# A change to a kernel

A Trainium2 kernel in Tile for eight cores. Each change is traced through the code before it is run; then its result is given, and at the end why.

## The inputs

From the reference program:

~~~python
D_MODEL = 1024
BATCH = 1
SEQ = 512
DEPTH = 1
HEAD_DIM = 64
D_MIX = D_MODEL
D_MOBA = D_MIX // 2
D_RET = D_MIX - D_MOBA
N_HEADS_MOBA = D_MOBA // HEAD_DIM
N_HEADS_RET = D_RET // HEAD_DIM
N_PROJ = 3 * D_MOBA + 4 * D_RET
MOBA_BLOCK = 256
MOBA_TOPK = 3
Q_BLOCK = 128
RET_CHUNK = 256
REL_BUCKETS = 32
REL_MAX_DIST = 128
ROPE_BASE = 10000.0
D_FF = ((8 * D_MODEL // 3 + 255) // 256) * 256
CONV_WIDTH = 3
EPS = 1e-6
NEG = -1e30
kernel_name = 'hybrid_moba_retention_block'
_drawn_inputs = setup_float32
def setup_float32(seed: int = 0) -> dict:
    key = jax.random.key(0)
    ks = jax.random.split(key, 12)
    L = DEPTH
    def nrm(k, shape, scale):
        return jax.random.normal(k, shape, jnp.float32) * scale
    return {
        'x': nrm(ks[0], (BATCH, SEQ, D_MODEL), 1.0),
        'norm_mix_pre': 1.0 + nrm(ks[1], (L, D_MODEL), 0.05),
        'w_in': nrm(ks[2], (L, D_MODEL, N_PROJ), D_MODEL ** -0.5),
        'rel_bias': nrm(ks[3], (REL_BUCKETS, N_HEADS_MOBA), 0.5),
        'w_out': nrm(ks[4], (L, D_MIX, D_MODEL), D_MIX ** -0.5),
        'norm_mix_post': 1.0 + nrm(ks[5], (L, D_MODEL), 0.05),
        'norm_ffn_pre': 1.0 + nrm(ks[6], (L, D_MODEL), 0.05),
        'w_up': nrm(ks[7], (L, D_MODEL, 2 * D_FF), D_MODEL ** -0.5),
        'conv_w': nrm(ks[8], (L, CONV_WIDTH, 2 * D_FF), CONV_WIDTH ** -0.5),
        'conv_b': nrm(ks[9], (L, 2 * D_FF), 0.02),
        'w_down': nrm(ks[10], (L, D_FF, D_MODEL), D_FF ** -0.5),
        'norm_ffn_post': 1.0 + nrm(ks[11], (L, D_MODEL), 0.05),
    }
def setup_float32(seed=0):
    import zlib
    import numpy as np
    out = dict(_drawn_inputs(seed))
    spreads = {}
    factors = {'conv_b': 3.396}
    for name, (base, spread) in spreads.items():
        noise = np.random.default_rng([zlib.crc32(name.encode()), seed]).standard_normal(out[name].shape)
        drawn = base * np.exp(spread * noise) if base else spread * noise
        out[name] = __import__('jax').numpy.asarray(drawn.astype(out[name].dtype))
    for name, factor in factors.items():
        out[name] = (out[name] * factor).astype(out[name].dtype)
    return out
def setup_inputs():
    return {k: jnp.asarray(v).astype(jnp.bfloat16) for k, v in setup_float32(0).items()}
~~~

## The kernel

This version passes the check below.

~~~python
import math
import ml_dtypes
import numpy as np
import concourse.bass as bass
from concourse import mybir
A = mybir.AluOpType
F = mybir.ActivationFunctionType
AX = mybir.AxisListType
BF = mybir.dt.bfloat16
F32 = mybir.dt.float32
E = mybir.EngineType
GROUPS = [list(range(8))]
EPS = 1e-6
MT = (128, 128, 96)
def input_shard_spec():
    return {"rel_bias": (None, ("core_a", "core_b", "hbm"))}
def _consts():
    bf = ml_dtypes.bfloat16
    n = np.arange(512)
    nf = np.maximum(n, 1).astype(np.float32)
    large = 16 + (np.log(nf / np.float32(16)) / np.float32(math.log(8.0)) * np.float32(16)).astype(np.int32)
    bucket = np.where(n < 16, n, np.minimum(large, 31))
    onehot = np.zeros((33, 640), np.float32)
    for u in range(640):
        onehot[bucket[511 - u] if u <= 511 else 32, u] = 1.0
    inv = np.float32(10000.0) ** (-np.arange(0, 64, 2, dtype=np.float32) / np.float32(64))
    ang = np.arange(512, dtype=np.float32)[None, :] * inv[:, None].astype(np.float32)
    cos, sin = np.cos(ang).astype(np.float64), np.sin(ang).astype(np.float64)
    tab = np.zeros((8, 128, 1024))
    for h in range(8):
        lg = math.log(1.0 - 2.0 ** (-5.0 - h))
        qd = np.exp((n - 256) * lg)[None, :]
        kd = np.exp((256 - n) * lg)[None, :] / 8
        tab[h, :, :512] = np.concatenate([cos * qd, cos * qd, cos * kd, cos * kd], 0)
        tab[h, :, 512:] = np.concatenate([sin * qd, sin * qd, sin * kd, sin * kd], 0)
    rot = np.zeros((128, 128), np.float32)
    for b in (0, 64):
        for m in range(32):
            rot[b + m + 32, b + m] = -1.0
            rot[b + m, b + m + 32] = 1.0
    ident = np.eye(128, dtype=np.float32)
    flip = ident[::-1].copy()
    p = np.arange(128)
    mask = (p[None, :] >= p[:, None]).astype(np.float32)
    quad = (p[:, None] % 32 == p[None, :] % 32).astype(np.float32)
    sel = (np.arange(4)[:, None] == p[None, :] // 32).astype(np.float32)
    mats = np.concatenate([ident, flip, rot, mask], 1)
    return mats.astype(bf), onehot.astype(bf), tab.astype(bf), quad, sel.astype(bf)
def kernel(tc, ins, outs):
    nc = tc.nc
    out = outs[0]
    x = ins["x"][0]
    w_in, w_out, w_up, w_down = ins["w_in"][0], ins["w_out"][0], ins["w_up"][0], ins["w_down"][0]
    mats_np, onehot_np, tab_np, quad_np, sel_np = _consts()
    mats_d = nc.inline_tensor(mats_np, name="mats")
    onehot_d = nc.inline_tensor(onehot_np, name="onehot")
    tab_d = nc.inline_tensor(tab_np, name="tabs")
    quad_d = nc.inline_tensor(quad_np, name="quadm")
    sel_d = nc.inline_tensor(sel_np, name="selm")
    r_dram = nc.dram_tensor("r_scratch", [640], BF)
    pid = nc.sync.partition_id()
    pidg = nc.gpsimd.partition_id()
    with tc.sbuf_pool(name="sb", bufs=1) as sb, tc.psum_pool(name="pt", bufs=2) as ppt, tc.psum_pool(name="pm", bufs=6) as ppm:
        def S(shape, dt, name):
            return sb.tile(shape, dt, name=name)
        def MM():
            return ppm.tile([128, 512], F32, name="mm")
        def TP():
            return ppt.tile([128, 1024], BF, name="tp")
        def load(eng, dst, s):
            eng.dma_start(out=dst, in_=s)
        bulk = []
        def bulk_load(dst, s):
            d = nc.sync.dma_start(out=dst, in_=s)
            if len(bulk) >= 3:
                tc.add_manual_dep(d.ins, bulk[-3].ins.name, mybir.DependencyInfo(mybir.DependencyClass.Sync, mybir.DependencyReason.SCHED_ONLY))
            bulk.append(d)
        start = tc.manual_schedule(engines={E.PE, E.Activation, E.DVE, E.SP})
        start.__enter__()
        mats = S([128, 512], BF, "mats")
        nc.scalar.dma_start(out=mats[:], in_=mats_d[:])
        nc.scalar.preload_act_table_set("natural_log_exp_and_others")
        ident, flip, rot, cmask = (mats[:, 128 * i:128 * i + 128] for i in range(4))
        wz = S([128, 512], BF, "wz")
        nc.vector.memset(wz[:], 0.0)
        rb = S([33, 1], BF, "rb")
        nc.vector.memset(rb[:], -1e30)
        eps = S([128, 1], F32, "eps")
        nc.vector.memset(eps[:], EPS)
        oneh = S([33, 640], BF, "oneh")
        nc.gpsimd.dma_start(out=oneh[:], in_=onehot_d[:])
        prow = S([8, 128], BF, "prow")
        xs = []
        for i in range(4):
            t = S([128, 1024], BF, f"xs{i}")
            load(nc.sync, t[:], x[i * 128:(i + 1) * 128, :])
            xs.append(t)
            if i == 0:
                load(nc.sync, prow[:], ins["norm_mix_pre"][0].rearrange("(k p) -> k p", p=128))
            if i == 1:
                load(nc.sync, rb[0:32, :], ins["rel_bias"][:, :])
        win = S([128, 8, 7, 64], BF, "win")
        wiv = w_in.rearrange("(k p) (g c) -> p k g c", p=128, c=512)
        for k in range(8):
            load(nc.sync, win[:, k], wiv[:, k, :, bass.ds(pid * 64, 64)])
        tab = S([128, 1024], BF, "tab")
        load(nc.sync, tab[:], tab_d[:][bass.ds(pid, 1)].rearrange("o p f -> (o p) f"))
        hb = S([128, 512], BF, "hb")
        base = r_dram[:]
        hb_src = bass.AP(base.tensor, base.offset, [[1, 128], [1, 512]])
        def rsqrt(dst, src, tmp):
            nc.scalar.activation(tmp, src, F.Ln, bias=eps[:])
            nc.scalar.activation(dst, tmp, F.Exp, scale=-0.5)
        def warm(n, ps=None):
            ps = MM() if ps is None else ps
            for _ in range(n):
                nc.tensor.matmul(ps[:], lhsT=wz[:, 0:128], rhs=wz[:], start=True, stop=True)
        warm(6)
        pc = TP()
        nc.tensor.transpose(pc[:, 0:8], prow[:], ident[0:8, 0:8])
        gcol = S([128, 16], F32, "gcol")
        nc.vector.tensor_copy(out=gcol[:, 0:8], in_=pc[:, 0:8])
        gb = S([128, 8, 128], BF, "gb")
        nc.gpsimd.tensor_copy(out=gb[:], in_=gcol[:, 0:8].unsqueeze(2).to_broadcast([128, 8, 128]))
        quad = S([128, 128], F32, "quad")
        load(nc.gpsimd, quad[:], quad_d[:])
        sel = S([4, 128], BF, "sel")
        load(nc.gpsimd, sel[:], sel_d[:])
        gp = S([4, 2, 256], BF, "gp")
        load(nc.gpsimd, gp[:, 0], ins["norm_mix_post"][0].rearrange("(q c) -> q c", q=4))
        load(nc.gpsimd, gp[:, 1], ins["norm_ffn_post"][0].rearrange("(q c) -> q c", q=4))
        xres = S([128, 2, 256], BF, "xres")
        xv = x.rearrange("(h s) (q c) -> q s h c", h=2, q=4)
        for q in range(4):
            load(nc.gpsimd, xres[32 * q:32 * q + 32], xv[q][bass.ds(pidg * 32, 32)])
        prow2 = S([8, 128], BF, "prow2")
        load(nc.gpsimd, prow2[:], ins["norm_ffn_pre"][0].rearrange("(k p) -> k p", p=128))
        cwrow = S([4, 2, 352], BF, "cwrow")
        cwv = ins["conv_w"][0].rearrange("j (g n) -> j g n", g=2)
        cbv = ins["conv_b"].rearrange("j (g n) -> j g n", g=2)
        load(nc.gpsimd, cwrow[0:3], cwv[:, :, bass.ds(pidg * 352, 352)])
        load(nc.gpsimd, cwrow[3:4], cbv[:, :, bass.ds(pidg * 352, 352)])
        hT0 = S([128, 8, 512], BF, "hT0")
        ssq = S([128, 4], F32, "ssq")
        lnv = S([128, 4], F32, "lnv")
        rstd = S([128, 4], F32, "rstd")
        junk = S([128, 1024], BF, "junk")
        def norm_x(h):
            for i in (2 * h, 2 * h + 1):
                nc.scalar.activation(junk[:], xs[i][:], F.Square, scale=1.0 / 32, accum_out=ssq[:, i:i + 1])
            rsqrt(rstd[:, 2 * h:2 * h + 2], ssq[:, 2 * h:2 * h + 2], lnv[:, 2 * h:2 * h + 2])
            for i in (2 * h, 2 * h + 1):
                nc.vector.tensor_scalar(out=xs[i][:], in0=xs[i][:], scalar1=rstd[:, i:i + 1], scalar2=None, op0=A.mult)
        def trans_x(*tiles):
            for i in tiles:
                tp = TP()
                for k in range(8):
                    nc.tensor.transpose(tp[:, k * 128:(k + 1) * 128], xs[i][:, k * 128:(k + 1) * 128], ident)
                nc.vector.tensor_tensor(out=hT0[:, :, i * 128:(i + 1) * 128], in0=tp[:].rearrange("p (k s) -> p k s", k=8), in1=gb[:], op=A.mult)
        Tp = [None, None]
        VG = [None, None]
        def proj(h, ks):
            if Tp[h] is None:
                Tp[h], VG[h] = MM(), MM()
            hs_ = slice(256 * h, 256 * h + 256)
            for k in ks:
                st, sp = k == 0, k == 7
                nc.tensor.matmul(Tp[h][:, 256:512], lhsT=win[:, k, 3:5, :], rhs=hT0[:, k, hs_], start=st, stop=sp, skip_group_check=True)
                nc.tensor.matmul(Tp[h][:, 0:256], lhsT=win[:, k, 0:2, :], rhs=hT0[:, k, hs_], start=False, stop=sp, skip_group_check=True)
                for ii in range(2):
                    i = 2 * h + ii
                    lh = hT0[:, k, i * 128:(i + 1) * 128]
                    nc.tensor.matmul(VG[h][:, ii * 192:ii * 192 + 64], lhsT=lh, rhs=win[:, k, 2, :], start=st and ii == 0, stop=sp, skip_group_check=True)
                    nc.tensor.matmul(VG[h][:, ii * 192 + 64:ii * 192 + 192], lhsT=lh, rhs=win[:, k, 5:7, :], start=False, stop=sp, skip_group_check=True)
        qm, km = S([64, 512], BF, "qm"), S([64, 512], BF, "km")
        qr, kr = S([64, 512], BF, "qr"), S([64, 512], BF, "kr")
        vv = S([128, 4, 128], BF, "vv")
        mx, sm, ri = S([128, 4], F32, "mx"), S([128, 4], F32, "sm"), S([128, 4], F32, "ri")
        st6, mv = S([128, 4, 6], F32, "st6"), S([128, 4, 2], F32, "mv")
        lny, ry = S([128, 4], F32, "lny"), S([128, 4], F32, "ry")
        sil = S([128, 4, 64], F32, "sil")
        yn = S([128, 4, 64], F32, "yn")
        yR = [S([128, 8, 32], BF, f"yR{h}") for h in range(2)]
        a_mark = {}
        def scores(sp, c0, i, start):
            n = 128 * (i + 1)
            nc.tensor.matmul(sp[:, c0:c0 + n], lhsT=flip, rhs=hb[:, 512 - n:512], start=start, stop=False, skip_group_check=True)
            nc.tensor.matmul(sp[:, c0:c0 + n], lhsT=qm[:, i * 128:(i + 1) * 128], rhs=km[:, 0:n], start=False, stop=True, skip_group_check=True)
            return sp[:, c0:c0 + n]
        def softmax(i, s):
            n = 128 * (i + 1)
            nc.vector.tensor_reduce(out=mx[:, i:i + 1], in_=s, axis=AX.X, op=A.max, negate=True)
            P = S([128, n], BF, f"P{i}")
            nc.scalar.activation(P[:], s, F.Exp, bias=mx[:, i:i + 1], accum_out=sm[:, i:i + 1])
            return P
        def transP(i, P, eng):
            n = 128 * (i + 1)
            tp = TP()
            for j in range(i + 1):
                a_mark[f"PT{i // 2}"] = nc.tensor.transpose(tp[:, j * 128:(j + 1) * 128], P[:, j * 128:(j + 1) * 128], ident)
            PT = S([128, n], BF, f"PT{i}")
            if eng == "a":
                nc.scalar.activation(PT[:], tp[:, 0:n], F.Copy)
            else:
                nc.vector.tensor_copy(out=PT[:], in_=tp[:, 0:n])
            return PT
        def attention(h):
            hs_ = slice(256 * h, 256 * h + 256)
            i0, i2 = 2 * h, slice(2 * h, 2 * h + 2)
            T, V = Tp[h], VG[h]
            V3 = V[:, 0:384].rearrange("p (i c) -> p i c", i=2)
            raw = S([128, 256], BF, f"raw{h}")
            nc.scalar.activation(raw[:], T[:, 256:512], F.Copy)
            nc.scalar.activation(qm[:, hs_], T[0:64, 0:256], F.Copy, scale=0.125)
            yield "evac"
            m1, m2 = S([128, 256], BF, f"m1{h}"), S([128, 256], BF, f"m2{h}")
            nc.vector.tensor_tensor(out=m1[:], in0=raw[:], in1=tab[:, 256 * h:256 * h + 256], op=A.mult)
            sw = MM()
            nc.tensor.matmul(sw[:, 0:256], lhsT=rot, rhs=raw[:], start=True, stop=True)
            nc.vector.tensor_tensor(out=m2[:], in0=sw[:, 0:256], in1=tab[:, 512 + 256 * h:768 + 256 * h], op=A.mult)
            nc.vector.tensor_tensor(out=qr[:, hs_], in0=m1[0:64], in1=m2[0:64], op=A.add)
            nc.vector.tensor_tensor(out=kr[:, hs_], in0=m1[64:128], in1=m2[64:128], op=A.add)
            nc.vector.tensor_copy(out=km[:, hs_], in_=T[64:128, 0:256])
            yield "rot"
            s0t = MM()
            s0 = scores(s0t, 0, i0, True)
            s1 = scores(s0t, 128, i0 + 1, False) if h == 0 else scores(MM(), 0, i0 + 1, True)
            P0 = softmax(i0, s0)
            P1 = softmax(i0 + 1, s1)
            nc.vector.reciprocal(out=ri[:, i2], in_=sm[:, i2])
            yield "scores"
            at = S([128, 4, 256], BF, f"at{h}")
            aps = [MM() for _ in range(h + 1)]
            for j in list(range(2 * h, 2 * h + 2)) + list(range(2 * h)):
                off = 128 if j == 2 * h + 1 else 0
                c0 = 256 * (j % 2) + off
                nc.tensor.matmul(aps[j // 2][:, c0:256 * (j % 2) + 256], lhsT=kr[:, j * 128:(j + 1) * 128], rhs=qr[:, 256 * h + off:256 * h + 256], start=j % 2 == 0, stop=True, skip_group_check=True)
            j = 2 * h
            nc.vector.tensor_tensor(out=at[:, j, 0:128], in0=aps[h][:, 0:128], in1=cmask, op=A.mult)
            nc.scalar.activation(at[:, j, 128:256], aps[h][:, 128:256], F.Copy)
            nc.vector.tensor_tensor(out=at[:, j + 1, 128:256], in0=aps[h][:, 384:512], in1=cmask, op=A.mult)
            if h:
                nc.scalar.activation(at[:, 0:2, :], aps[0][:].rearrange("p (j c) -> p j c", j=2), F.Copy)
            nc.vector.tensor_copy(out=vv[:, i2], in_=V3[:, :, 0:128])
            yield "retA"
            gc, e = S([128, 2, 64], F32, f"gc{h}"), S([128, 2, 64], F32, f"ge{h}")
            nc.vector.tensor_scalar(out=gc[:], in0=V3[:, :, 128:192], scalar1=-80.0, scalar2=None, op0=A.max)
            nc.scalar.activation(e[:], gc[:], F.Exp, scale=-1.0)
            nc.scalar.activation(e[:], e[:], F.Ln, bias=1.0)
            nc.scalar.activation(e[:], e[:], F.Exp, scale=-1.0)
            (nc.gpsimd if h == 0 else nc.vector).tensor_tensor(out=sil[:, i2], in0=gc[:], in1=e[:], op=A.mult)
            yield "gate"
            YO = MM()
            Yv = YO[:, 0:128].rearrange("p (i c) -> p i c", i=2)
            Ov = s0t[:, 384:512].rearrange("p (i c) -> p i c", i=2)
            for ii in range(2):
                i = 2 * h + ii
                for j in range(i + 1):
                    nc.tensor.matmul(Yv[:, ii], lhsT=at[:, j, ii * 128:ii * 128 + 128], rhs=vv[:, j, 64:128], start=ii == 0 and j == 0, stop=j == i, skip_group_check=True)
            for i in (i0, i0 + 1):
                nc.vector.bn_stats(out=st6[:, i, :], in_=Yv[:, i - i0])
            for i in (i0, i0 + 1):
                nc.vector.bn_aggr(out=mv[:, i, :], in_=st6[:, i, :])
            rsqrt(ry[:, i2], mv[:, i2, 1], lny[:, i2])
            yield "Y"
            PT0 = transP(i0, P0, "v")
            PT1 = transP(i0 + 1, P1, "a")
            yield "PT"
            ycat = S([128, 2, 128], BF, f"ycat{h}")
            nc.vector.tensor_tensor(out=yn[:, i2], in0=Yv, in1=mv[:, i2, 0:1].to_broadcast([128, 2, 64]), op=A.subtract)
            nc.vector.tensor_tensor(out=sil[:, i2], in0=sil[:, i2], in1=ry[:, i2].unsqueeze(2).to_broadcast([128, 2, 64]), op=A.mult)
            nc.vector.tensor_tensor(out=ycat[:, :, 64:128], in0=yn[:, i2], in1=sil[:, i2], op=A.mult)
            for ii, PT in ((0, PT0), (1, PT1)):
                i = 2 * h + ii
                for j in range(i + 1):
                    nc.tensor.matmul(Ov[:, ii], lhsT=PT[:, j * 128:(j + 1) * 128], rhs=vv[:, j, 0:64], start=ii == 0 and j == 0, stop=j == i, skip_group_check=True)
            nc.vector.tensor_tensor(out=ycat[:, :, 0:64], in0=Ov, in1=ri[:, i2].unsqueeze(2).to_broadcast([128, 2, 64]), op=A.mult)
            yield "PV"
            yT = S([128, 8, 32], BF, f"yT{h}")
            tp = TP()
            for ii in range(2):
                nc.tensor.transpose(tp[:, ii * 128:(ii + 1) * 128], ycat[:, ii, :], ident)
            nc.vector.tensor_copy(out=yT[:].rearrange("p a b -> p (a b)"), in_=tp[:, 0:256])
            a2a(yR[h][:], yT[:])
            yield "send"
        def a2a(dst, src):
            with tc.collective(replica_groups=GROUPS, shared_outs=[dst], sems=1) as cc:
                (r,) = cc.sems
                inc = cc.remote_dma_broadcast_einops(dst, src, remote_sem=r, rearrange="R p S f -> S p R f")
                cc.wait_inc(r, inc, acquire=[dst])
        def gather(dst, src):
            with tc.collective(replica_groups=GROUPS, shared_outs=[dst], sems=1) as cc:
                (r,) = cc.sems
                inc = cc.remote_dma_broadcast_einops(dst, src, remote_sem=r, repeat="R p f -> S p R f")
                cc.wait_inc(r, inc, acquire=[dst])
        cw = S([128, 6, 4], F32, "cw")
        gpb = S([128, 2, 256], BF, "gpb")
        halo = S([128, 6, 2], F32, "halo")
        def params():
            pc2 = TP()
            nc.tensor.transpose(pc2[:, 32:40], prow2[:], ident[0:8, 0:8])
            nc.vector.tensor_copy(out=gcol[:, 8:16], in_=pc2[:, 32:40])
            for g in range(2):
                for t in range(3):
                    nc.tensor.transpose(pc2[0:MT[t], (g * 3 + t) * 4:(g * 3 + t) * 4 + 4], cwrow[:, g, 128 * t:128 * t + MT[t]], ident[0:4, 0:4])
            for g in range(2):
                nc.vector.tensor_copy(out=cw[:, g * 3:g * 3 + 2, :], in_=pc2[:, g * 12:g * 12 + 8].rearrange("p (t j) -> p t j", j=4))
                nc.vector.tensor_copy(out=cw[0:96, g * 3 + 2, :], in_=pc2[0:96, g * 12 + 8:g * 12 + 12])
            gpp = MM()
            nc.tensor.matmul(gpp[:], lhsT=sel[:], rhs=gp[:].rearrange("q a c -> q (a c)"), start=True, stop=True)
            nc.scalar.activation(gpb[:], gpp[:].rearrange("p (a c) -> p a c", a=2), F.Copy)
            nc.vector.memset(halo[:], 0.0)
        x2 = [S([128, 256], F32, f"x2{h}") for h in range(2)]
        hT = [S([128, 8, 256], BF, f"hT{h}") for h in range(2)]
        def sq(src, name):
            q = S([128, 1], F32, name + "q")
            j = S([128, 256], BF, name + "j")
            nc.scalar.activation(j[:], src, F.Square, scale=1.0 / 32, accum_out=q[:])
            return q
        def total(q, name):
            pp = TPF()
            nc.tensor.matmul(pp[:, 0:1], lhsT=quad[:], rhs=q[:], start=True, stop=True, skip_group_check=True)
            ln, rs = S([128, 1], F32, name + "l"), S([128, 1], F32, name + "r")
            rsqrt(rs[:], pp[:, 0:1], ln[:])
            return rs
        def TPF():
            return MM()
        def wout(h):
            z = MM()
            for k in range(8):
                for q in range(4):
                    nc.tensor.matmul(z[32 * q:32 * q + 32, 0:256], lhsT=yR[h][:, k, :], rhs=wo[:, k, 256 * q:256 * q + 256], start=k == 0, stop=k == 7, tile_position=(0, 32 * q))
            yield "z"
            zt = S([128, 256], F32, f"zt{h}")
            q1 = sq(z[:, 0:256], f"n1{h}")
            nc.vector.tensor_tensor(out=zt[:], in0=z[:, 0:256], in1=gpb[:, 0], op=A.mult)
            r1 = total(q1, f"n1{h}")
            nc.vector.scalar_tensor_tensor(out=x2[h][:], in0=zt[:], scalar=r1[:], in1=xres[:, h], op0=A.mult, op1=A.add)
            yield "n1"
            r2 = total(sq(x2[h][:], f"n2{h}"), f"n2{h}")
            hn = S([128, 256], BF, f"hn{h}")
            nc.vector.tensor_scalar(out=hn[:], in0=x2[h][:], scalar1=r2[:], scalar2=None, op0=A.mult)
            yield "n2"
            tp = TP()
            for c in range(2):
                nc.tensor.transpose(tp[:, c * 128:(c + 1) * 128], hn[:, c * 128:(c + 1) * 128], ident)
            hs = S([128, 8, 32], BF, f"hs{h}")
            nc.vector.tensor_tensor(
                out=hs[:].rearrange("p (q c) r -> p c q r", c=2),
                in0=tp[:, 0:256].rearrange("p (c q r) -> p c q r", c=2, q=4),
                in1=gcol[:, 8:16].rearrange("p (q c) -> p c q", c=2).unsqueeze(3).to_broadcast([128, 2, 4, 32]), op=A.mult)
            gather(hT[h][:], hs[:].rearrange("p k r -> p (k r)"))
            yield "hs"
        fs = [[None] * 3, [None] * 3]
        cv = {}
        def up(h, t, g):
            M = MT[t]
            ps = MM()
            hv = hT[h][:].rearrange("p R (k r) -> p R k r", k=8)
            for k in range(8):
                nc.tensor.matmul(ps[0:M, 2:258].rearrange("p (R r) -> p R r", R=8), lhsT=wup[:, k, g, 128 * t:128 * t + M], rhs=hv[:, :, k, :], start=k == 0, stop=k == 7)
            gi = g * 3 + t
            c = cw[0:M, gi, :]
            u = S([128, 256], F32, f"u{h}{t}{g}")
            nc.scalar.activation(ps[0:M, 0:2], halo[0:M, gi], F.Copy)
            nc.scalar.activation(u[0:M, :], ps[0:M, 2:258], F.Identity, bias=c[:, 3:4], scale=c[:, 2:3])
            if h == 0:
                nc.scalar.activation(halo[0:M, gi], ps[0:M, 256:258], F.Copy)
            nc.vector.scalar_tensor_tensor(out=u[0:M, :], in0=ps[0:M, 1:257], scalar=c[:, 1:2], in1=u[0:M, :], op0=A.mult, op1=A.add)
            uo = u if g == 0 else S([128, 256], BF, f"ub{h}{t}")
            nc.vector.scalar_tensor_tensor(out=uo[0:M, :], in0=ps[0:M, 0:256], scalar=c[:, 0:1], in1=u[0:M, :], op0=A.mult, op1=A.add)
            cv[h, t, g] = uo
        def act(h, t):
            M = MT[t]
            ga = S([128, 256], BF, f"ga{h}{t}")
            nc.scalar.activation(ga[0:M, :], cv[h, t, 0][0:M, :], F.Gelu_apprx_tanh)
            f = S([128, 256], BF, f"f{h}{t}")
            if M < 128:
                nc.gpsimd.memset(f[M:128, :], 0.0)
            nc.vector.tensor_tensor(out=f[0:M, :], in0=ga[0:M, :], in1=cv[h, t, 1][0:M, :], op=A.mult)
            fR = S([128, 8, 32], BF, f"fR{h}{t}")
            a2a(fR[:], f[:].rearrange("p (R r) -> p R r", R=8))
            fs[h][t] = fR
        def down(h, t, y2):
            for R in range(8):
                for q in range(4):
                    nc.tensor.matmul(y2[32 * q:32 * q + 32, 0:256], lhsT=fs[h][t][0:MT[t], R, :], rhs=wd[t][0:MT[t], R, 256 * q:256 * q + 256], start=t == 0 and R == 0, stop=t == 2 and R == 7, tile_position=(0, 32 * q))
        oR = [S([128, 8, 256], BF, f"oR{h}") for h in range(2)]
        def finish(h, y2):
            q3 = sq(y2[:, 0:256], f"n3{h}")
            yt = S([128, 256], F32, f"yt{h}")
            nc.vector.tensor_tensor(out=yt[:], in0=y2[:, 0:256], in1=gpb[:, 1], op=A.mult)
            r3 = total(q3, f"n3{h}")
            o = S([128, 256], BF, f"o{h}")
            nc.vector.scalar_tensor_tensor(out=o[:], in0=yt[:], scalar=r3[:], in1=x2[h][:], op0=A.mult, op1=A.add)
            gather(oR[h][:], o[:])
        def store(h):
            ov = out[0].rearrange("(h R r) (q c) -> h q r R c", h=2, R=8, q=4)
            for q in range(4):
                eng = nc.sync if h == 0 or q % 2 == 0 else nc.scalar
                eng.dma_start(out=ov[h, q], in_=oR[h][32 * q:32 * q + 32])
        norm_x(0)
        rrow = S([1, 640], BF, "rrow")
        for c in range(2):
            rp = MM()
            nc.tensor.matmul(rp[0:1, 0:320], lhsT=rb[:], rhs=oneh[:, c * 320:(c + 1) * 320], start=True, stop=True)
            nc.scalar.activation(rrow[:, c * 320:(c + 1) * 320], rp[0:1, 0:320], F.Copy)
        nc.gpsimd.dma_start(out=r_dram[:].rearrange("(o n) -> o n", o=1), in_=rrow[:])
        nc.sync.dma_start(out=hb[:], in_=hb_src)
        wo = S([128, 8, 1024], BF, "wo")
        wov = w_out.rearrange("(h r p) d -> h p r d", p=64, h=2)
        for c in range(4):
            for h in range(2):
                load(nc.sync, wo[64 * h:64 * h + 64, 2 * c:2 * c + 2], wov[h][:, 2 * c:2 * c + 2])
        wup = S([128, 8, 2, 352], BF, "wup")
        wuv = w_up.rearrange("(k p) (g n) -> p k g n", p=128, g=2)
        for kk in range(4):
            for g in range(2):
                bulk_load(wup[:, 2 * kk:2 * kk + 2, g], wuv[:, 2 * kk:2 * kk + 2, g, bass.ds(pid * 352, 352)])
        wd = []
        for t in range(3):
            w = S([128, 8, 1024], BF, f"wd{t}")
            for R in range(8):
                bulk_load(w[0:MT[t], R], w_down[352 * R + 128 * t:352 * R + 128 * t + MT[t], :])
            wd.append(w)
        warm(5)
        trans_x(0, 1)
        norm_x(1)
        proj(0, range(0, 4))
        trans_x(2)
        proj(0, range(4, 8))
        trans_x(3)
        Tp[1], VG[1] = MM(), MM()
        start.__exit__(None, None, None)
        mid = tc.manual_schedule(engines={E.PE})
        mid.__enter__()
        a0, a1 = attention(0), attention(1)
        next(a0)
        proj(1, range(0, 1))
        next(a0)
        proj(1, range(1, 2))
        next(a0)
        proj(1, range(2, 3))
        next(a0)
        next(a0)
        proj(1, range(3, 5))
        next(a0)
        proj(1, range(5, 6))
        next(a0)
        proj(1, range(6, 8))
        next(a1)
        next(a0)
        next(a1)
        next(a0)
        next(a1)
        next(a1)
        next(a1)
        next(a1)
        next(a1)
        params()
        w0, w1 = wout(0), wout(1)
        next(w0)
        next(a1)
        next(w0)
        next(a1)
        next(w0)
        next(w0)
        mid.__exit__(None, None, None)
        end = tc.manual_schedule(engines={E.PE, E.Activation, E.DVE, E.SP})
        end.__enter__()
        next(w1)
        up(0, 0, 0)
        next(w1)
        up(0, 0, 1)
        up(0, 1, 0)
        next(w1)
        up(0, 1, 1)
        next(w1)
        nc.scalar.preload_act_table_set("gelu_apprx_tanh_and_others")
        act(0, 0)
        act(0, 1)
        for h, t in ((0, 2), (1, 0), (1, 1), (1, 2)):
            up(h, t, 0)
            up(h, t, 1)
            act(h, t)
        nc.scalar.preload_act_table_set("natural_log_exp_and_others")
        y0, y1 = MM(), MM()
        for t in range(3):
            down(0, t, y0)
        for t in range(2):
            down(1, t, y1)
        finish(0, y0)
        down(1, 2, y1)
        store(0)
        finish(1, y1)
        store(1)
        end.__exit__(None, None, None)
~~~

## The check

Each version is built for the chip and then run in the instruction-level simulator with its race detector on. The run must end, and the outputs must be finite and agree with the reference within bounds. A version can fail by a data race, a semaphore race, a deadlock, NaN or inf, wrong values, a read of memory that it has not written, or a refusal by the build. The simulator fills memory that was never written with NaN and refuses most reads of bytes that still belong to an earlier tile. Tile gives a tile its slot at its first write; tiles of one tag take their slots in the order in which the code first writes them, while other ready work may be reordered; a deadlock over slots is found when the kernel is built.

## Change 1, to the kernel above

~~~diff
--- before.py
+++ after.py
@@ -75,7 +75,7 @@
             if len(bulk) >= 3:
                 tc.add_manual_dep(d.ins, bulk[-3].ins.name, mybir.DependencyInfo(mybir.DependencyClass.Sync, mybir.DependencyReason.SCHED_ONLY))
             bulk.append(d)
-        start = tc.manual_schedule(engines={E.PE, E.Activation, E.DVE, E.SP})
+        start = tc.manual_schedule(engines={E.PE, E.Activation, E.DVE, E.SP, E.Pool})
         start.__enter__()
         mats = S([128, 512], BF, "mats")
         nc.scalar.dma_start(out=mats[:], in_=mats_d[:])
@@ -172,14 +172,16 @@
                     lh = hT0[:, k, i * 128:(i + 1) * 128]
                     nc.tensor.matmul(VG[h][:, ii * 192:ii * 192 + 64], lhsT=lh, rhs=win[:, k, 2, :], start=st and ii == 0, stop=sp, skip_group_check=True)
                     nc.tensor.matmul(VG[h][:, ii * 192 + 64:ii * 192 + 192], lhsT=lh, rhs=win[:, k, 5:7, :], start=False, stop=sp, skip_group_check=True)
-        qm, km = S([64, 512], BF, "qm"), S([64, 512], BF, "km")
-        qr, kr = S([64, 512], BF, "qr"), S([64, 512], BF, "kr")
+        qm, km = S([128, 512], BF, "qm"), S([128, 512], BF, "km")
+        qr, kr = S([128, 512], BF, "qr"), S([128, 512], BF, "kr")
+        for w in (qm, km, qr, kr):
+            nc.gpsimd.memset(w[64:128, :], 0.0)
         vv = S([128, 4, 128], BF, "vv")
         mx, sm, ri = S([128, 4], F32, "mx"), S([128, 4], F32, "sm"), S([128, 4], F32, "ri")
-        st6, mv = S([128, 4, 6], F32, "st6"), S([128, 4, 2], F32, "mv")
+        mv = S([128, 4], F32, "mv")
         lny, ry = S([128, 4], F32, "lny"), S([128, 4], F32, "ry")
         sil = S([128, 4, 64], F32, "sil")
-        yn = S([128, 4, 64], F32, "yn")
+        yn = S([128, 4, 64], BF, "yn")
         yR = [S([128, 8, 32], BF, f"yR{h}") for h in range(2)]
         a_mark = {}
         def scores(sp, c0, i, start):
@@ -187,12 +189,6 @@
             nc.tensor.matmul(sp[:, c0:c0 + n], lhsT=flip, rhs=hb[:, 512 - n:512], start=start, stop=False, skip_group_check=True)
             nc.tensor.matmul(sp[:, c0:c0 + n], lhsT=qm[:, i * 128:(i + 1) * 128], rhs=km[:, 0:n], start=False, stop=True, skip_group_check=True)
             return sp[:, c0:c0 + n]
-        def softmax(i, s):
-            n = 128 * (i + 1)
-            nc.vector.tensor_reduce(out=mx[:, i:i + 1], in_=s, axis=AX.X, op=A.max, negate=True)
-            P = S([128, n], BF, f"P{i}")
-            nc.scalar.activation(P[:], s, F.Exp, bias=mx[:, i:i + 1], accum_out=sm[:, i:i + 1])
-            return P
         def transP(i, P, eng):
             n = 128 * (i + 1)
             tp = TP()
@@ -211,24 +207,28 @@
             V3 = V[:, 0:384].rearrange("p (i c) -> p i c", i=2)
             raw = S([128, 256], BF, f"raw{h}")
             nc.scalar.activation(raw[:], T[:, 256:512], F.Copy)
-            nc.scalar.activation(qm[:, hs_], T[0:64, 0:256], F.Copy, scale=0.125)
-            yield "evac"
+            nc.scalar.activation(qm[0:64, hs_], T[0:64, 0:256], F.Copy, scale=0.125)
+            yield "raw"
+            gc, e = S([128, 2, 64], F32, f"gc{h}"), S([128, 2, 64], F32, f"ge{h}")
+            nc.vector.tensor_scalar(out=gc[:], in0=V3[:, :, 128:192], scalar1=-80.0, scalar2=None, op0=A.max)
+            vs = S([128, 2], F32, f"vs{h}")
+            nc.vector.tensor_reduce(out=vs[:], in_=V3[:, :, 64:128], axis=AX.X, op=A.add)
+            nc.vector.tensor_copy(out=vv[:, i2, 0:64], in_=V3[:, :, 0:64])
+            nc.vector.scalar_tensor_tensor(out=vv[:, i2, 64:128], in0=vs[:].unsqueeze(2).to_broadcast([128, 2, 64]), scalar=-1.0 / 64, in1=V3[:, :, 64:128], op0=A.mult, op1=A.add)
+            nc.scalar.activation(e[:], gc[:], F.Exp, scale=-1.0)
+            nc.scalar.activation(e[:], e[:], F.Ln, bias=1.0)
+            nc.scalar.activation(e[:], e[:], F.Exp, scale=-1.0)
+            nc.gpsimd.tensor_tensor(out=sil[:, i2], in0=gc[:], in1=e[:], op=A.mult)
+            yield "gate"
             m1, m2 = S([128, 256], BF, f"m1{h}"), S([128, 256], BF, f"m2{h}")
             nc.vector.tensor_tensor(out=m1[:], in0=raw[:], in1=tab[:, 256 * h:256 * h + 256], op=A.mult)
             sw = MM()
             nc.tensor.matmul(sw[:, 0:256], lhsT=rot, rhs=raw[:], start=True, stop=True)
             nc.vector.tensor_tensor(out=m2[:], in0=sw[:, 0:256], in1=tab[:, 512 + 256 * h:768 + 256 * h], op=A.mult)
-            nc.vector.tensor_tensor(out=qr[:, hs_], in0=m1[0:64], in1=m2[0:64], op=A.add)
-            nc.vector.tensor_tensor(out=kr[:, hs_], in0=m1[64:128], in1=m2[64:128], op=A.add)
-            nc.vector.tensor_copy(out=km[:, hs_], in_=T[64:128, 0:256])
+            nc.vector.tensor_tensor(out=qr[0:64, hs_], in0=m1[0:64], in1=m2[0:64], op=A.add)
+            nc.vector.tensor_tensor(out=kr[0:64, hs_], in0=m1[64:128], in1=m2[64:128], op=A.add)
+            nc.vector.tensor_copy(out=km[0:64, hs_], in_=T[64:128, 0:256])
             yield "rot"
-            s0t = MM()
-            s0 = scores(s0t, 0, i0, True)
-            s1 = scores(s0t, 128, i0 + 1, False) if h == 0 else scores(MM(), 0, i0 + 1, True)
-            P0 = softmax(i0, s0)
-            P1 = softmax(i0 + 1, s1)
-            nc.vector.reciprocal(out=ri[:, i2], in_=sm[:, i2])
-            yield "scores"
             at = S([128, 4, 256], BF, f"at{h}")
             aps = [MM() for _ in range(h + 1)]
             for j in list(range(2 * h, 2 * h + 2)) + list(range(2 * h)):
@@ -241,15 +241,16 @@
             nc.vector.tensor_tensor(out=at[:, j + 1, 128:256], in0=aps[h][:, 384:512], in1=cmask, op=A.mult)
             if h:
                 nc.scalar.activation(at[:, 0:2, :], aps[0][:].rearrange("p (j c) -> p j c", j=2), F.Copy)
-            nc.vector.tensor_copy(out=vv[:, i2], in_=V3[:, :, 0:128])
-            yield "retA"
-            gc, e = S([128, 2, 64], F32, f"gc{h}"), S([128, 2, 64], F32, f"ge{h}")
-            nc.vector.tensor_scalar(out=gc[:], in0=V3[:, :, 128:192], scalar1=-80.0, scalar2=None, op0=A.max)
-            nc.scalar.activation(e[:], gc[:], F.Exp, scale=-1.0)
-            nc.scalar.activation(e[:], e[:], F.Ln, bias=1.0)
-            nc.scalar.activation(e[:], e[:], F.Exp, scale=-1.0)
-            (nc.gpsimd if h == 0 else nc.vector).tensor_tensor(out=sil[:, i2], in0=gc[:], in1=e[:], op=A.mult)
-            yield "gate"
+            yield "A"
+            s0t = MM()
+            s0 = scores(s0t, 0, i0, True)
+            s1 = scores(s0t, 128, i0 + 1, False) if h == 0 else scores(MM(), 0, i0 + 1, True)
+            yield "S"
+            nc.vector.tensor_reduce(out=mx[:, i0:i0 + 1], in_=s0, axis=AX.X, op=A.max, negate=True)
+            nc.vector.tensor_reduce(out=mx[:, i0 + 1:i0 + 2], in_=s1, axis=AX.X, op=A.max, negate=True)
+            P0 = S([128, 128 * (i0 + 1)], BF, f"P{i0}")
+            nc.scalar.activation(P0[:], s0, F.Exp, bias=mx[:, i0:i0 + 1], accum_out=sm[:, i0:i0 + 1])
+            yield "P0"
             YO = MM()
             Yv = YO[:, 0:128].rearrange("p (i c) -> p i c", i=2)
             Ov = s0t[:, 384:512].rearrange("p (i c) -> p i c", i=2)
@@ -257,23 +258,27 @@
                 i = 2 * h + ii
                 for j in range(i + 1):
                     nc.tensor.matmul(Yv[:, ii], lhsT=at[:, j, ii * 128:ii * 128 + 128], rhs=vv[:, j, 64:128], start=ii == 0 and j == 0, stop=j == i, skip_group_check=True)
-            for i in (i0, i0 + 1):
-                nc.vector.bn_stats(out=st6[:, i, :], in_=Yv[:, i - i0])
-            for i in (i0, i0 + 1):
-                nc.vector.bn_aggr(out=mv[:, i, :], in_=st6[:, i, :])
-            rsqrt(ry[:, i2], mv[:, i2, 1], lny[:, i2])
+            for ii in range(2):
+                nc.scalar.activation(yn[:, i0 + ii], Yv[:, ii], F.Square, scale=0.125, accum_out=mv[:, i0 + ii:i0 + ii + 1])
             yield "Y"
+            P1 = S([128, 128 * (i0 + 2)], BF, f"P{i0 + 1}")
+            nc.scalar.activation(P1[:], s1, F.Exp, bias=mx[:, i0 + 1:i0 + 2], accum_out=sm[:, i0 + 1:i0 + 2])
+            yield "P1"
+            rsqrt(ry[:, i2], mv[:, i2], lny[:, i2])
+            yield "ry"
             PT0 = transP(i0, P0, "v")
-            PT1 = transP(i0 + 1, P1, "a")
-            yield "PT"
+            yield "T0"
+            PT1 = transP(i0 + 1, P1, "v")
+            yield "T1"
             ycat = S([128, 2, 128], BF, f"ycat{h}")
-            nc.vector.tensor_tensor(out=yn[:, i2], in0=Yv, in1=mv[:, i2, 0:1].to_broadcast([128, 2, 64]), op=A.subtract)
-            nc.vector.tensor_tensor(out=sil[:, i2], in0=sil[:, i2], in1=ry[:, i2].unsqueeze(2).to_broadcast([128, 2, 64]), op=A.mult)
-            nc.vector.tensor_tensor(out=ycat[:, :, 64:128], in0=yn[:, i2], in1=sil[:, i2], op=A.mult)
+            for ii in range(2):
+                nc.vector.scalar_tensor_tensor(out=ycat[:, ii, 64:128], in0=Yv[:, ii], scalar=ry[:, i0 + ii:i0 + ii + 1], in1=sil[:, i0 + ii], op0=A.mult, op1=A.mult)
+            yield "yr"
             for ii, PT in ((0, PT0), (1, PT1)):
                 i = 2 * h + ii
                 for j in range(i + 1):
                     nc.tensor.matmul(Ov[:, ii], lhsT=PT[:, j * 128:(j + 1) * 128], rhs=vv[:, j, 0:64], start=ii == 0 and j == 0, stop=j == i, skip_group_check=True)
+            nc.vector.reciprocal(out=ri[:, i2], in_=sm[:, i2])
             nc.vector.tensor_tensor(out=ycat[:, :, 0:64], in0=Ov, in1=ri[:, i2].unsqueeze(2).to_broadcast([128, 2, 64]), op=A.mult)
             yield "PV"
             yT = S([128, 8, 32], BF, f"yT{h}")
@@ -317,14 +322,14 @@
             j = S([128, 256], BF, name + "j")
             nc.scalar.activation(j[:], src, F.Square, scale=1.0 / 32, accum_out=q[:])
             return q
-        def total(q, name):
-            pp = TPF()
+        def tot(q):
+            pp = MM()
             nc.tensor.matmul(pp[:, 0:1], lhsT=quad[:], rhs=q[:], start=True, stop=True, skip_group_check=True)
-            ln, rs = S([128, 1], F32, name + "l"), S([128, 1], F32, name + "r")
-            rsqrt(rs[:], pp[:, 0:1], ln[:])
-            return rs
-        def TPF():
-            return MM()
+            return pp
+        def rs(pp, name):
+            ln, r = S([128, 1], F32, name + "l"), S([128, 1], F32, name + "r")
+            rsqrt(r[:], pp[:, 0:1], ln[:])
+            return r
         def wout(h):
             z = MM()
             for k in range(8):
@@ -334,10 +339,14 @@
             zt = S([128, 256], F32, f"zt{h}")
             q1 = sq(z[:, 0:256], f"n1{h}")
             nc.vector.tensor_tensor(out=zt[:], in0=z[:, 0:256], in1=gpb[:, 0], op=A.mult)
-            r1 = total(q1, f"n1{h}")
+            p1 = tot(q1)
+            yield "n1a"
+            r1 = rs(p1, f"n1{h}")
             nc.vector.scalar_tensor_tensor(out=x2[h][:], in0=zt[:], scalar=r1[:], in1=xres[:, h], op0=A.mult, op1=A.add)
             yield "n1"
-            r2 = total(sq(x2[h][:], f"n2{h}"), f"n2{h}")
+            p2 = tot(sq(x2[h][:], f"n2{h}"))
+            yield "n2a"
+            r2 = rs(p2, f"n2{h}")
             hn = S([128, 256], BF, f"hn{h}")
             nc.vector.tensor_scalar(out=hn[:], in0=x2[h][:], scalar1=r2[:], scalar2=None, op0=A.mult)
             yield "n2"
@@ -390,10 +399,10 @@
             q3 = sq(y2[:, 0:256], f"n3{h}")
             yt = S([128, 256], F32, f"yt{h}")
             nc.vector.tensor_tensor(out=yt[:], in0=y2[:, 0:256], in1=gpb[:, 1], op=A.mult)
-            r3 = total(q3, f"n3{h}")
+            r3 = rs(tot(q3), f"n3{h}")
             o = S([128, 256], BF, f"o{h}")
             nc.vector.scalar_tensor_tensor(out=o[:], in0=yt[:], scalar=r3[:], in1=x2[h][:], op0=A.mult, op1=A.add)
-            gather(oR[h][:], o[:])
+            return o
         def store(h):
             ov = out[0].rearrange("(h R r) (q c) -> h q r R c", h=2, R=8, q=4)
             for q in range(4):
@@ -405,7 +414,7 @@
             rp = MM()
             nc.tensor.matmul(rp[0:1, 0:320], lhsT=rb[:], rhs=oneh[:, c * 320:(c + 1) * 320], start=True, stop=True)
             nc.scalar.activation(rrow[:, c * 320:(c + 1) * 320], rp[0:1, 0:320], F.Copy)
-        nc.gpsimd.dma_start(out=r_dram[:].rearrange("(o n) -> o n", o=1), in_=rrow[:])
+        nc.scalar.dma_start(out=r_dram[:].rearrange("(o n) -> o n", o=1), in_=rrow[:])
         nc.sync.dma_start(out=hb[:], in_=hb_src)
         wo = S([128, 8, 1024], BF, "wo")
         wov = w_out.rearrange("(h r p) d -> h p r d", p=64, h=2)
@@ -427,55 +436,52 @@
         trans_x(0, 1)
         norm_x(1)
         proj(0, range(0, 4))
-        trans_x(2)
+        trans_x(2, 3)
         proj(0, range(4, 8))
-        trans_x(3)
         Tp[1], VG[1] = MM(), MM()
         start.__exit__(None, None, None)
-        mid = tc.manual_schedule(engines={E.PE})
-        mid.__enter__()
-        a0, a1 = attention(0), attention(1)
-        next(a0)
-        proj(1, range(0, 1))
-        next(a0)
-        proj(1, range(1, 2))
-        next(a0)
-        proj(1, range(2, 3))
-        next(a0)
-        next(a0)
-        proj(1, range(3, 5))
-        next(a0)
-        proj(1, range(5, 6))
-        next(a0)
-        proj(1, range(6, 8))
-        next(a1)
-        next(a0)
-        next(a1)
-        next(a0)
-        next(a1)
-        next(a1)
-        next(a1)
-        next(a1)
-        next(a1)
-        params()
-        w0, w1 = wout(0), wout(1)
-        next(w0)
-        next(a1)
-        next(w0)
-        next(a1)
-        next(w0)
-        next(w0)
-        mid.__exit__(None, None, None)
         end = tc.manual_schedule(engines={E.PE, E.Activation, E.DVE, E.SP})
         end.__enter__()
-        next(w1)
+        a0, a1 = attention(0), attention(1)
+        w0, w1 = wout(0), wout(1)
+        def go(g, *names):
+            for n in names:
+                got = next(g)
+                assert got == n, (got, n)
+        go(a0, "raw", "gate", "rot")
+        proj(1, range(0, 3))
+        go(a0, "A", "S", "P0", "Y")
+        proj(1, range(3, 5))
+        go(a0, "P1", "ry", "T0")
+        proj(1, range(5, 6))
+        go(a0, "T1")
+        proj(1, range(6, 7))
+        go(a0, "yr", "PV")
+        proj(1, range(7, 8))
+        go(a0, "send")
+        go(a1, "raw", "gate")
+        params()
+        go(a1, "rot", "A")
+        go(w0, "z")
+        go(a1, "S")
+        go(w0, "n1a")
+        go(a1, "P0", "Y")
+        go(w0, "n1")
+        go(a1, "P1")
+        go(w0, "n2a")
+        go(a1, "ry", "T0")
+        go(w0, "n2", "hs")
+        go(a1, "T1", "yr", "PV", "send")
+        warm(5)
+        go(w1, "z", "n1a")
         up(0, 0, 0)
-        next(w1)
+        go(w1, "n1")
         up(0, 0, 1)
+        go(w1, "n2a")
         up(0, 1, 0)
-        next(w1)
+        go(w1, "n2")
         up(0, 1, 1)
-        next(w1)
+        go(w1, "hs")
         nc.scalar.preload_act_table_set("gelu_apprx_tanh_and_others")
         act(0, 0)
         act(0, 1)
@@ -489,9 +495,15 @@
             down(0, t, y0)
         for t in range(2):
             down(1, t, y1)
-        finish(0, y0)
+        o0 = finish(0, y0)
         down(1, 2, y1)
+        o1 = finish(1, y1)
+        with tc.collective(replica_groups=GROUPS, shared_outs=[oR[0][:], oR[1][:]], sems=2) as cc:
+            ra, rb_ = cc.sems
+            ia = cc.remote_dma_broadcast_einops(oR[0][:], o0[:], remote_sem=ra, repeat="R p f -> S p R f")
+            ib = cc.remote_dma_broadcast_einops(oR[1][:], o1[:], remote_sem=rb_, repeat="R p f -> S p R f")
+            cc.wait_inc(ra, ia, acquire=[oR[0][:]])
+            cc.wait_inc(rb_, ib, acquire=[oR[1][:]])
         store(0)
-        finish(1, y1)
         store(1)
         end.__exit__(None, None, None)
~~~

### Trace

1. The diff, in order.
 - `start` adds `E.Pool` to its ordered engines.
 - `qm, km, qr, kr` grow to 128 partitions, with `nc.gpsimd.memset(w[64:128, :], 0.0)`. `st6` goes, `mv` becomes [128, 4], `yn` becomes BF.
 - `softmax` is removed and inlined.
 - `attention` is reordered into 14 yields. The gate comes early, `vv` is centred through the new `vs`, and bn_stats/bn_aggr give way to two Square activations. PT1 is evacuated on DVE.
 - `total`/`TPF` become `tot` and `rs`, and `wout` gains two yields.
 - `finish` returns `o`, and one collective with `sems=2` replaces two gathers.
 - The `r_dram` store moves from the Pool queue to ACT.
 - `trans_x(2, 3)` is merged, `mid` disappears, and `go` checks yield names. A `warm(5)` is added.

2. Generator names, since `assert got == n` would stop the build. `attention` yields raw, gate, rot, A, S, P0, Y, P1, ry, T0, T1, yr, PV, send. The calls for `a0` give exactly that list, and so do those for `a1`, through `go(a1, "T1", "yr", "PV", "send")`. `wout` yields z, n1a, n1, n2a, n2, hs, and both `w0` and `w1` consume that sequence. No leftover call to `softmax`, `total`, `TPF` or `st6` remains. Closed.

3. Does Pool order in `start` make a cycle? Pool issues the `oneh` load, the `gb` copy (which needs `gcol`, from PE and DVE work already traced), the parameter loads, then four memsets. The old Pool store of `rrow` would have stood after these, but it is now `nc.scalar.dma_start(...)`, behind the ACT copies that fill `rrow`. PE's `rp` matmuls need `oneh` and `rb`, both loaded earlier in the trace. Every wait points backwards in trace order, so there is no cycle here.

4. DRAM scratch: ACT queue writes `r_dram`, then `nc.sync.dma_start(out=hb[:], in_=hb_src)` reads words 0..638 of 640. Two queues do not order themselves; the Trainium skill's DMA page asks for a wait on the first DMA's completion. `hb_src` is built on `base.tensor`, the same tensor, so the read is visible as a RAW against the write and Tile emits that wait. The store itself reads `rrow` written by ACT, also a tracked dependency. Closed.

5. K=128 operands. `scores` uses `lhsT=qm[:, ...]` and `rhs=km[:, 0:n]`. Rows 0..63 come from `qm[0:64, hs_]` and `km[0:64, hs_]`; rows 64..127 from the memset over all 512 columns. For h=1, i=3, n=512: km columns 0:256 were written at h=0 and 256:512 in the h=1 "rot" section, before "S". `kr`/`qr` are the same. The added products are 0*0, finite. The memset target is SBUF, legal for Pool. No unwritten byte is read.

6. Centred values. Is dropping the mean subtraction right? Y = sum_j a_ij v_j is linear, so its mean over 64 dims is sum_j a_ij mean(v_j). The code writes `vv[..., 64:128]` as vs * (-1/64) + v, and `vs` sums the same 64 columns. So Y has mean zero apart from bf16 rounding. Square with `scale=0.125` accumulates (y/8)^2, that is, sum(y^2)/64, the variance. `rsqrt` adds eps as before. Shapes: `vs` [128,2] broadcasts to [128,2,64]; V3 slice is [128,2,64]. Only one tensor input is in PSUM, which the PSUM page requires. Accumulators `mv` and `vs` are F32. Values stand.

7. The final product. Before: (Y-mean) * (sil*ry). Now `scalar_tensor_tensor(in0=Yv[:, ii], scalar=ry[:, i0+ii...], in1=sil[:, i0+ii])`, the same product with `ry` a [P,1] pointer and `sil` in SBUF. `sil` is written by Pool for both halves from `gc` and `e`, both SBUF. `yn` is only a discarded output of the Square. Correct.

8. PSUM bits in `s0t`. At h=0 the first flip matmul has start=True and clears the bank; s1 at 128:384 starts with False onto clear bits, overwrites, then accumulates. Ov at 384:512 starts after both P0 and P1 exps in trace order; it clears bits, not data. At h=1 s0 spans 0:384 and s1 has its own bank. `mx` of s1 on DVE and P0 on ACT touch one bank at h=0; Tile serialises same-bank pairs of engines within a tensor. YO: start only at ii=0, j=0, and ii=1 overwrites clear columns. Sound.

9. Slots of `mm`, 6. In first-write order: warm, rp, rp, warm, Tp0, VG0, then sw0 (7th), Tp1, VG1, aps, s0t, YO. Live at YO: Tp1, VG1, s0t, YO = 4, since Tp0 ends with the `km` copy and VG0 with `vv`, both before proj(1). A strict ring would hand gpp the first slot and sw1 the slot of Tp1, whose last reader `km` follows `m2`, which needs sw1: would that lock? The pool allocates from free slots rather than a fixed ring, and aps, s0t and YO of h=0 are free by then. Not a lock.

10. Later counts. a1 "A": two aps. After w0 "z": z0. "S": s0t, s1t, so 3 with z0. "n1a": p1 makes 4, then z0 ends with `zt`. "Y": s0t, s1t, YO, p1 = 4. "n1" ends p1; "P1" ends s1t; "n2a" adds p2, giving 3. After PV only the warm tile, z1 and a `tot` tile or an `up` tile are alive: z1 ends in n1a; p1 plus one ps is 2. In the tail y0, y1 and one `tot` make 3. `tp` has 2 slots: each is filled on PE and emptied on DVE immediately afterwards, including `pc2` and the `hs` tile. No lock.

11. proj(1) trips: ranges 0-3, 3-5, 5-6, 6-7, 7-8 cover k=0..7 once. k=0 gives start, k=7 stop, and `a1` "raw" follows k=7. `hT0` columns 256:512 come from `trans_x(2, 3)`, before. Complete.

12. Ordered engines while waiting on peers. `go(w0, "z")` puts PE on `yR[0]` before a1 "S". Each core's send of `yR[0]` precedes its own wait and takes its data from a0, finished earlier in trace order. No core needs another's a1 for that, so there is no cross-core cycle. `w1` "z" waits on `yR[1]` after a1 "send", the same argument. `params()` precedes "n1a", so `gpb` and `gcol[:, 8:16]` are written before use.

13. The merged collective. Two broadcasts write different tiles, `oR[0]` and `oR[1]`, with `remote_sem=ra` and `remote_sem=rb_`; each has its own `wait_inc` acquiring its own tile. With one semaphore, arrivals for one could satisfy the other's wait; with two they cannot. `store(0)` and `store(1)` follow both waits. `o0` and `o1` have distinct names and last until the sends. `rb_` does not hide `rb`. The internals of `tc.collective` are left out; nothing printed limits it to one send.

14. Remaining places. `warm(5)` writes an own tile from `wz`, nobody reads it. `ri` is taken after `sm` of both halves is written. `vv`, `at`, `PT` indices are unchanged: `at[:, i0+1, 0:128]` is never written and the Y loop, bounded by j <= i, never reads it. SBUF per-partition widths do not grow beyond the 8-byte `vs` tiles.

15. Weighing. No fault met. The riskiest new access is the K=128 read of `qm`/`km`/`qr`/`kr`, closed by `nc.gpsimd.memset(w[64:128, :], 0.0)`; next the merged collective, closed by separate `ra` and `rb_`, with a remainder of doubt in the unseen builder. The forecast is that it runs to the end with matching values.

Verdict before the run: it passes the check (chance of passing: 85 in 100).

### Result

The version passed the check.

## Why change 1 passed

A near version read memory that it had not written, or went out of bounds:

~~~text
concourse.bass_interp.WorkerFailure: Worker process crashed during simulation: 1 (exit code 1), 2 (exit code 1), 3 (exit code 1), 4 (exit code 1), 5 (exit code 1), 6 (exit code 1), 7 (exit code 1), 8 (exit code 1)
Worker 1 raised RuntimeError: Attempt to read data for sbuf tensor gpb_198 (id: 48) accessed memory that's uninitialized
(The other workers' errors are in this exception's `raised`, and on stderr.)
~~~

From that version to this one:

~~~diff
--- before.py
+++ after.py
@@ -460,5 +460,7 @@
         proj(1, range(7, 8))
         go(a0, "send")
-        go(a1, "raw", "gate", "rot", "A")
+        go(a1, "raw", "gate")
+        params()
+        go(a1, "rot", "A")
         go(w0, "z")
         go(a1, "S")
@@ -467,5 +469,4 @@
         go(w0, "n1")
         go(a1, "P1")
-        params()
         go(w0, "n2a")
         go(a1, "ry", "T0")
~~~

The easiest place to break is the first read of `gpb`. `params()` is its writer, by `nc.scalar.activation(gpb[:], gpp[:]...`. The first reader is `in1=gpb[:, 0]` in the `zt` product, which runs when `go(w0, "n1a")` is called. Here `params()` stands after `go(a1, "raw", "gate")`, before `go(w0, "z")` and `go(w0, "n1a")`, so the writer is traced first and the `zt` product depends on it.

The near version called `params()` only after `go(a1, "P1")`, past both `go(w0, "n1a")` and `go(w0, "n1")`. Then `zt` found no earlier writer to depend on. Its message says that a read of `gpb_198` hit memory "that's uninitialized". It does not name the reading instruction; the only read of `gpb` traced ahead of `params()` there is `zt` of `w0`.

The rule, from the code and confirmed by that message: a tile must be written in trace order before its first reader, since dependencies follow the order in which accesses are traced. The kernel before the change kept it too, with `params()` ahead of `w0, w1 = wout(0), wout(1)`.

The other risks close as well: zeroed rows 64 to 127 for the K=128 operands, one semaphore per final broadcast, and zero-mean `vv` columns for the removed mean subtraction.

On a chip. No chip run of this version is shown, and a pass in the simulator leaves that open.

The trace in hindsight. The forecast was right. Step 12 decided it with "`params()` precedes "n1a", so `gpb` and `gcol[:, 8:16]` are written before use", though step 15 ranked the K=128 reads as riskier.

Step 10's "p1 makes 4, then z0 ends with `zt`" is not the trace order: `zt`, the last reader of `z`, is traced before `p1 = tot(q1)`, so counted in trace order the live tiles at p1 are `s0t`, s1's tile and p1, which is 3. Its "y0, y1 and one `tot` make 3" is likewise not a count in trace order: `yt`, the last reader of `y0`, is traced before `tot(q3)`, so at most 2 of these are live in trace order. The limit of 6 is met either way.

Step 13 left the internals of `tc.collective` open, and step 9 relied on slots not being a fixed ring. The pass settles both for this kernel.

To carry over. When a helper that fills shared tiles is moved among interleaved generators, find which resumed section first reads each of its tiles, and check that the helper call is traced before that resumption.
